# A change to a kernel

A Trainium2 kernel in Tile. Each change is traced through the code before it is run; then its result is given, and at the end why.

## The inputs

From the reference program:

~~~python
D_MODEL = 1024
BATCH = 1
SEQ = 512
DEPTH = 2
DEC_BATCH = 8
DEC_SEQ = 1
PAST_LEN = 4096
PAGE_SIZE = 128
RET_HEADS = 4
RET_WIDTH = D_MODEL // 2
RET_DV = RET_WIDTH // RET_HEADS
RET_DK = RET_DV // 2
CONV_A_WIDTH = D_MODEL // 4
CONV_A_K = 31
CONV_C_WIDTH = D_MODEL - RET_WIDTH - CONV_A_WIDTH
CONV_C_K = 3
MIX_WIDTH = RET_WIDTH + CONV_A_WIDTH + CONV_C_WIDTH
IN_SPLITS = (RET_HEADS * RET_DK, RET_HEADS * RET_DK, RET_WIDTH, RET_WIDTH,
             CONV_A_WIDTH, CONV_A_WIDTH, CONV_C_WIDTH, CONV_C_WIDTH, CONV_C_WIDTH)
IN_WIDTH = sum(IN_SPLITS)
D_FF = ((8 * D_MODEL // 3 + 255) // 256) * 256
RET_CHUNK = 128
ROPE_BASE = 10000.0
EPS = 1e-6
kernel_name = "hybrid_retention_conformer_shortconv_decoder_step"
_drawn_inputs = setup_inputs
def setup_inputs(seed: int = 0) -> dict:
    key = jax.random.key(seed)
    ks = jax.random.split(key, 24)
    f32 = jnp.float32
    n = lambda k, shape, s: (jax.random.normal(k, shape, f32) * s)
    return {
        "x_prompt": n(ks[0], (BATCH, SEQ, D_MODEL), 1.0),
        "x_sample": n(ks[1], (DEC_BATCH, DEC_SEQ, D_MODEL), 1.0),
        "c_prompt": n(ks[2], (BATCH, D_MODEL), 1.0),
        "c_sample": n(ks[3], (DEC_BATCH, D_MODEL), 1.0),
        "state_ret": n(ks[4], (DEPTH, DEC_BATCH, RET_HEADS, RET_DK, RET_DV), 0.5),
        "state_conv_a": n(ks[5], (DEPTH, DEC_BATCH, CONV_A_K - 1, CONV_A_WIDTH), 0.5),
        "state_conv_c": n(ks[6], (DEPTH, DEC_BATCH, CONV_C_K - 1, CONV_C_WIDTH), 0.5),
        "ada_w": n(ks[7], (DEPTH, D_MODEL, 6 * D_MODEL), 0.5 * D_MODEL ** -0.5),
        "ada_b": n(ks[8], (DEPTH, 6 * D_MODEL), 0.01),
        "norm_pre_mix": 1.0 + n(ks[9], (DEPTH, D_MODEL), 0.05),
        "norm_post_mix": 1.0 + n(ks[10], (DEPTH, D_MODEL), 0.05),
        "norm_pre_ffn": 1.0 + n(ks[11], (DEPTH, D_MODEL), 0.05),
        "norm_post_ffn": 1.0 + n(ks[12], (DEPTH, D_MODEL), 0.05),
        "w_in": n(ks[13], (DEPTH, D_MODEL, IN_WIDTH), D_MODEL ** -0.5),
        "w_out": n(ks[14], (DEPTH, MIX_WIDTH, D_MODEL), MIX_WIDTH ** -0.5),
        "ret_gn_g": 1.0 + n(ks[15], (DEPTH, RET_WIDTH), 0.05),
        "conv_a_w": n(ks[16], (DEPTH, CONV_A_K, CONV_A_WIDTH), CONV_A_K ** -0.5),
        "conv_a_b": n(ks[17], (DEPTH, CONV_A_WIDTH), 0.01),
        "conv_a_ln_g": 1.0 + n(ks[18], (DEPTH, CONV_A_WIDTH), 0.05),
        "conv_a_ln_b": n(ks[19], (DEPTH, CONV_A_WIDTH), 0.01),
        "conv_c_w": n(ks[20], (DEPTH, CONV_C_K, CONV_C_WIDTH), CONV_C_K ** -0.5),
        "ffn_w1": n(ks[21], (DEPTH, D_MODEL, D_FF), D_MODEL ** -0.5),
        "ffn_w3": n(ks[22], (DEPTH, D_MODEL, D_FF), D_MODEL ** -0.5),
        "ffn_w2": n(ks[23], (DEPTH, D_FF, D_MODEL), D_FF ** -0.5),
    }
def setup_inputs(seed=0):
    import zlib
    import numpy as np
    out = dict(_drawn_inputs(seed))
    spreads = {}
    factors = {'norm_post_ffn': 2.734,
     'ret_gn_g': 4.195,
     'conv_a_b': 8.0,
     'conv_a_ln_g': 5.775,
     'conv_a_ln_b': 8.0}
    for name, (base, spread) in spreads.items():
        noise = np.random.default_rng([zlib.crc32(name.encode()), seed]).standard_normal(out[name].shape)
        drawn = base * np.exp(spread * noise) if base else spread * noise
        out[name] = __import__('jax').numpy.asarray(drawn.astype(out[name].dtype))
    for name, factor in factors.items():
        out[name] = (out[name] * factor).astype(out[name].dtype)
    return out
~~~

## The kernel

This version passes the check below. Parts that the changes do not touch are left out, as marked.

~~~python
import heapq
from contextlib import ExitStack
import concourse.bass as bass
import concourse.tile as tile
from concourse import mybir
from concourse._compat import with_exitstack
F32 = mybir.dt.float32
F32R = mybir.dt.float32r
AF = mybir.ActivationFunctionType
ALU = mybir.AluOpType
AX = mybir.AxisListType
PSUM = bass.MemoryType.PSUM
DEPTH = 2
D = 1024
KT = 8
T = 520
HW = 260
NP_ = 512
NB = 8
NF = 22
EPS = 1e-6
PAR = {}
# ... lines 23 to 27 left out
NPAR = _o
CON = {}
# ... lines 30 to 33 left out
NCON = _o
Q0, K0, V0, G0, AV0, AG0, CB0, CC0, CX0 = 0, 2, 4, 8, 12, 14, 16, 18, 20
class Bg:
    def __init__(self, gen):
        self.gen = gen
        self.done = False
        self.wake = 0.0
class Clock:
    def __init__(self):
        self.now = 0.0
        self.heap = []
        self.seq = 0
    def start(self, gen, delay=0.0):
        b = Bg(gen)
        self._push(b, delay)
        return b
    def _push(self, b, delay):
        b.wake = self.now + delay
        self.seq += 1
        heapq.heappush(self.heap, (b.wake, self.seq, b))
    def _step(self, b):
        try:
            d = next(b.gen)
            self._push(b, 0.0 if d is None else d)
        except StopIteration:
            b.done = True
    def adv(self, dt):
        self.now += dt
        while self.heap and self.heap[0][0] <= self.now:
            _, _, b = heapq.heappop(self.heap)
            if not b.done:
                self._step(b)
    def force(self, b, cond=None):
        while not b.done and not (cond and cond()):
            self.heap = [e for e in self.heap if e[2] is not b]
            heapq.heapify(self.heap)
            self._step(b)
@with_exitstack
def hybrid_decoder_kernel(ctx: ExitStack, tc: tile.TileContext, xT, cT, st_ret, st_ca, st_cc, ada0, ada_w, w_in, w_out,
# ... lines 73 to 75 left out
    V, S, G, PE = nc.vector, nc.scalar, nc.gpsimd, nc.tensor
    mult, add, sub = ALU.mult, ALU.add, ALU.subtract
    cp = ctx.enter_context(tc.tile_pool(name="cp", bufs=1))
    lp = ctx.enter_context(tc.tile_pool(name="lp", bufs=1))
    sp = ctx.enter_context(tc.tile_pool(name="sp", bufs=1))
    pp = ctx.enter_context(tc.tile_pool(name="pp", bufs=8, space=PSUM))
    ctx.enter_context(tc.manual_schedule())
    ck = Clock()
    uid = [0]
    def nm(s):
        uid[0] += 1
        return f"{s}{uid[0]}"
    def slot(dt=F32, shape=(128, 2, T)):
        return sp.tile(list(shape), dt, tag="s", bufs=22, name=nm("s"))
    def tmp():
        return sp.tile([128, HW], F32, tag="t", bufs=9, name=nm("t"))
    def bank():
        return pp.tile([128, 512], F32, tag="ps", name=nm("ps"))
    def mm(out, lhsT, rhs, start, stop, cost=0.0):
        PE.matmul(out, lhsT, rhs, start=start, stop=stop, skip_group_check=True)
        ck.now += cost
    def tr(out, in_, n):
        PE.transpose(out, in_, ident[:n, :n])
        ck.now += 0.2
    def dma(out, in_):
        nc.sync.dma_start(out=out, in_=in_)
    cin = cp.tile([128, KT, 9], F32, name="cin")
    dma(cin, cT)
    con = cp.tile([128, NCON], F32, name="con")
    dma(con, con_d)
    par = []
    for l in range(DEPTH):
        p = cp.tile([128, NPAR], F32, name=f"par{l}")
        dma(p, par_d[l])
        par.append(p)
    def cc(name):
        a, b = CON[name]
        return con[:, a:b]
    ident, cenx = cc("ident"), cc("cen")
    cen = cenx[:, 0:128]
    epsb = cp.tile([128, 1], F32, name="epsb")
    V.memset(epsb, EPS)
    dummy = cp.tile([128, 1], F32, name="dummy")
    sc = cp.tile([128, KT, 32], F32, name="sc")
    V.memset(sc, 0.0)
    S.activation(out=sc[:, :, 0:9], in_=cin, func=AF.Silu)
    one1024 = cp.tile([128, 128], F32, name="one1024")
    G.memset(one1024, 1.0 / 1024)
    one128 = cp.tile([128, 128], F32, name="one128")
    G.memset(one128, 1.0 / 128)
    one256 = cp.tile([128, 128], F32, name="one256")
    G.memset(one256, 1.0 / 256)
    sel = cp.tile([128, 512], F32R, name="sel")
    for h in range(4):
        V.tensor_copy(out=sel[:, h * 128:(h + 1) * 128], in_=ident[:, 32 * h:32 * h + 1].to_broadcast([128, 128]))
    def ars_table():
        S.activation(out=dummy, in_=epsb, func=AF.Abs_reciprocal_sqrt, bias=epsb)
    def silu_table():
        S.activation(out=dummy, in_=epsb, func=AF.Silu)
    X = cp.tile([128, KT, T], F32, name="X")
    def pr(l, name, i=None):
        a, b = PAR[name]
        return par[l][:, a:b] if i is None else par[l][:, a + i:a + i + 1]
    gneg = []
    for l in range(DEPTH):
        a, b = PAR["g_pre_mix"][0], PAR["ln_g"][1]
        g = cp.tile([128, b - a], F32, name=f"gneg{l}")
        V.tensor_scalar(out=g, in0=par[l][:, a:b], scalar1=-0.5, scalar2=None, op0=mult)
        gneg.append(g)
    def gn(l, name, i=None):
        a, b = PAR[name]
        o = PAR["g_pre_mix"][0]
        return gneg[l][:, a - o:b - o] if i is None else gneg[l][:, a - o + i:a - o + i + 1]
    modT = [cp.tile([128, 48, 9], F32, name=f"modT{l}") for l in range(DEPTH)]
    cf = [{n: cp.tile([128, KT, 9], F32, name=f"cf_{n}{l}") for n in ("Bm", "Am", "Bf", "Af")} for l in range(DEPTH)]
    def raw_tile():
        return sp.tile([128, 1024], F32, tag="raw", bufs=3, name=nm("raw"))
    def ada(l, g, gap):
        ps = None
        pend = None
        for k in range(KT + 1):
            nxt = None
            if k < KT:
                nxt = []
                for u in range(2):
                    r = slot(F32, (128, 1024))
                    c0 = g * 2048 + u * 1024
                    dma(r, ada_w[l, k * 128:(k + 1) * 128, c0:c0 + 1024])
                    nxt.append(r)
            if pend is not None:
                if ps is None:
                    ps = bank()
                for c in range(4):
                    mm(ps[32 * c:32 * c + 32, :], sc[:, k - 1, :], pend[c // 2][:, (c % 2) * 512:(c % 2) * 512 + 512],
                       k == 1, k == KT, 0.235)
            pend = nxt
            yield gap
        ms = slot()
        msf = ms.rearrange("p a b -> p (a b)")
        S.copy(out=msf[:, 0:512], in_=ps)
        yield 1.5
        pt = bank()
        for b in range(4):
            tr(pt[:, b * 128:(b + 1) * 128], msf[:, b * 128:(b + 1) * 128], 128)
        yield 0.5
        ab = pr(l, "ada_b")[:, g * 16:(g + 1) * 16]
        for c in range(4):
            V.tensor_tensor(
                out=modT[l][:, g * 16 + c * 4:g * 16 + c * 4 + 4, :],
                in0=pt.rearrange("p (b r) -> p b r", b=4)[:, :, c * 32:c * 32 + 9],
                in1=ab[:, c * 4:c * 4 + 4].unsqueeze(2).to_broadcast([128, 4, 9]), op=add)
    def coef(l, which, ms=slice(0, KT)):
        m = modT[l]
        n = ms.stop - ms.start
        if which in ("Bm", "Bf"):
            s0, gname = (8, "g_pre_mix") if which == "Bm" else (32, "g_pre_ffn")
            V.scalar_tensor_tensor(out=cf[l][which][:, ms, :], in0=m[:, s0 + ms.start:s0 + ms.stop, :], scalar=1.0,
                                   in1=gn(l, gname)[:, ms].unsqueeze(2).to_broadcast([128, n, 9]), op0=add, op1=mult)
        else:
            s0, gname = (16, "g_post_mix") if which == "Am" else (40, "g_post_ffn")
            V.tensor_tensor(out=cf[l][which], in0=m[:, s0:s0 + 8, :],
                            in1=gn(l, gname).unsqueeze(2).to_broadcast([128, KT, 9]), op=mult)
    def cols(h):
        return slice(h * HW, (h + 1) * HW)
    def npr(h):
        return HW if h == 0 else NP_ - HW
    def newton(ps_ap, y0, t2):
        S.activation(out=y0, in_=ps_ap, func=AF.Abs_reciprocal_sqrt, bias=epsb)
        yield 0.7
        V.tensor_tensor(out=t2, in0=y0, in1=y0, op=mult)
        V.scalar_tensor_tensor(out=t2, in0=ps_ap, scalar=EPS, in1=t2, op0=add, op1=mult)
        V.scalar_tensor_tensor(out=y0, in0=t2, scalar=-3.0, in1=y0, op0=add, op1=mult)
    class SumSq:
        def __init__(self):
            self.a = [None, None]
            self.n = 0
        def square(self, src):
            q = tmp()
            S.activation(out=q, in_=src, func=AF.Square)
            return q
        def accum(self, q):
            i = self.n % 2
            if self.a[i] is None:
                self.a[i] = q
            else:
                (V if i == 1 else G).tensor_tensor(out=self.a[i], in0=self.a[i], in1=q, op=add)
            self.n += 1
        def rstd(self, wait):
            yield wait
            V.tensor_tensor(out=self.a[1], in0=self.a[0], in1=self.a[1], op=add)
            yield 0.7
            ps = bank()
            mm(ps[:, :HW], one1024, self.a[1], True, True, 0.44)
            yield 0.3
            y0, t2 = self.a
            yield from newton(ps[:, :HW], y0, t2)
            self.r = y0
    def h_tile():
        return sp.tile([128, KT, 2, HW], F32R, tag="hh", bufs=2, name=nm("H"))
    def h_sample(l, H, r, B, sh0, ms):
        n = npr(1)
        w = ms.stop - ms.start
        Bt, md = cf[l][B], modT[l]
        us = tmp()
        us3 = us[:, 0:8 * w].rearrange("p (a b) -> p a b", a=w)
        V.tensor_tensor(out=us3, in0=X[:, ms, NP_:T], in1=Bt[:, ms, 1:9], op=mult)
        V.tensor_tensor(out=us3, in0=us3, in1=r[:, n:HW].unsqueeze(1).to_broadcast([128, w, NB]), op=mult)
        V.tensor_tensor(out=us3, in0=us3, in1=md[:, sh0 + ms.start:sh0 + ms.stop, 1:9], op=add)
        V.tensor_copy(out=H[:, ms, 0, n:HW], in_=us3)
        V.tensor_tensor(out=H[:, ms, 1, n:HW], in0=us3, in1=H[:, ms, 0, n:HW], op=sub)
    def h_u(l, h, H, r, B, sh0, m):
        n = npr(h)
        c0 = h * HW
        u = tmp()
        V.scalar_tensor_tensor(out=u[:, :n], in0=X[:, m, c0:c0 + n], scalar=cf[l][B][:, m, 0:1], in1=r[:, :n],
                               op0=mult, op1=mult)
        S.activation(out=H[:, m, 0, :n], in_=u[:, :n], func=AF.Identity, bias=modT[l][:, sh0 + m, 0:1])
        return u
    def h_lo(l, h, H, sh0, m, u):
        n = npr(h)
        V.scalar_tensor_tensor(out=H[:, m, 1, :n], in0=u[:, :n], scalar=modT[l][:, sh0 + m, 0:1],
                               in1=H[:, m, 0, :n], op0=add, op1=sub)
    def pre_h(l, h, H, r, B, sh0, prog):
        if h == 1:
            h_sample(l, H, r, B, sh0, slice(0, KT))
        us = {}
        for t in range(KT + 1):
            if t < KT:
                us[t] = h_u(l, h, H, r, B, sh0, t)
            if t:
                h_lo(l, h, H, sh0, t - 1, us.pop(t - 1))
                prog[0] = t
            yield 0.8
    def post_tile(l, h, r, A, Y, m):
        n = npr(h)
        c0 = h * HW
        z = tmp()
        V.scalar_tensor_tensor(out=z[:, :n], in0=Y[:, h, m, :n], scalar=cf[l][A][:, m, 0:1], in1=r[:, :n],
                               op0=mult, op1=mult)
        (G if m % 2 == 0 else V).tensor_tensor(out=X[:, m, c0:c0 + n], in0=X[:, m, c0:c0 + n], in1=z[:, :n], op=add)
    def post_sample(l, r, A, Y):
        n = npr(1)
        zs = tmp()
        zs3 = zs[:, 0:64].rearrange("p (a b) -> p a b", a=KT)
        V.tensor_tensor(out=zs3, in0=Y[:, 1, :, n:HW], in1=cf[l][A][:, :, 1:9], op=mult)
        V.tensor_tensor(out=zs3, in0=zs3, in1=r[:, n:HW].unsqueeze(1).to_broadcast([128, KT, NB]), op=mult)
        V.tensor_tensor(out=X[:, :, NP_:T], in0=X[:, :, NP_:T], in1=zs3, op=add)
    class Chain:
        def __init__(self, l, h, ss, A, Y, nxt):
            self.prog = [0]
            self.H = None
            self.bg = ck.start(self.run(l, h, ss, A, Y, nxt))
        def run(self, l, h, ss, A, Y, nxt):
            yield from ss.rstd(0.9)
            r = ss.r
            yield 0.0
            if h == 1:
                post_sample(l, r, A, Y)
            if nxt is None:
                for m in range(KT):
                    post_tile(l, h, r, A, Y, m)
                    if m % 2 == 1:
                        dma(yT[:, m - 1:m + 1, cols(h)], X[:, m - 1:m + 1, cols(h)])
                    yield 0.5
                return
            s2 = SumSq()
            q = {}
            for t in range(KT + 2):
                if t < KT:
                    post_tile(l, h, r, A, Y, t)
                if 0 <= t - 1 < KT:
                    q[t - 1] = s2.square(X[:, t - 1, cols(h)])
                if 0 <= t - 2:
                    s2.accum(q.pop(t - 2))
                yield 0.6
            yield from s2.rstd(0.6)
            nl, B, sh0 = nxt
            self.H = h_tile()
            yield from pre_h(nl, h, self.H, s2.r, B, sh0, self.prog)
        def need(self, k=KT - 1):
            ck.force(self.bg, lambda: self.prog[0] > k)
    specs = []
    def spec(src, n=8, tag="w"):
        specs.append((src, n, tag))
        return len(specs) - 1
    raws, units = {}, {}
    nraw, nunit = [0], [0]
    def ensure_raw(i):
        while nraw[0] <= min(i, len(specs) - 1):
            src, n, tag = specs[nraw[0]]
            r = raw_tile()
            dma(r[:, :n * 128], src)
            raws[nraw[0]] = r
            nraw[0] += 1
    wlive = [0]
    def free_unit(key):
        i = U[key]
        del units[i]
        if specs[i][2] == "w":
            wlive[0] -= 1
    def ensure_unit(i, must=0):
        while nunit[0] <= min(i, len(specs) - 1):
            j = nunit[0]
            _, n, tag = specs[j]
            if tag == "w":
                if wlive[0] == 4 and j > must:
                    return
                assert wlive[0] < 4
                wlive[0] += 1
            ensure_raw(j)
            raw = raws.pop(j)
            w = n * 128
            if tag == "w":
                hi = sp.tile([128, 1024], F32R, tag="w", bufs=8, name=nm("wh"))
                lo = sp.tile([128, 1024], F32R, tag="w", bufs=8, name=nm("wl"))
            else:
                hi, lo = slot(F32R, (128, 1024)), slot(F32R, (128, 1024))
            S.copy(out=hi[:, :w], in_=raw[:, :w])
            V.tensor_tensor(out=lo[:, :w], in0=raw[:, :w], in1=hi[:, :w], op=sub)
            units[j] = (hi, lo)
            nunit[0] += 1
            ensure_raw(j + 3)
    def mm3(ps, unit, j, hi, lo, first, last):
        w = slice(j * 128, (j + 1) * 128)
        mm(ps[:, :HW], unit[0][:, w], hi, first, False)
        mm(ps[:, :HW], unit[0][:, w], lo, False, False)
        mm(ps[:, :HW], unit[1][:, w], hi, False, last)
        ck.adv(0.3325)
    def split(dst_hi, dst_lo, src):
        S.copy(out=dst_hi, in_=src)
        V.tensor_tensor(out=dst_lo, in0=src, in1=dst_hi, op=sub)
    class Mixing:
        def __init__(self, l):
            self.l = l
            self.st = {}
            self.mix = [None] * 8
            self.sg = {}
            self.jobs = []
            self.mixjobs = {}
        def mixt(self, i):
            if self.mix[i] is None:
                self.mix[i] = slot(F32R)
            return self.mix[i]
        def go(self, gen, delay=0.0):
            b = ck.start(gen, delay)
            self.jobs.append(b)
            return b
        def begin(self):
            l = self.l
            self.ut, self.ba = [], []
            for t in range(2):
                s = slot(F32, (128, 1040))
                self.ut.append(s)
                b = s[:, 544:544 + 248].rearrange("p (b k) -> p b k", b=NB)
                self.ba.append(b)
                G.memset(s[:, 0:30], 0.0)
                dma(b[:, :, 0:30], st_ca[l, :, t])
            self.bc = lp.tile([128, 2, NB, 3], F32, tag="bc", name=nm("bc"))
            dma(self.bc[:, :, :, 0:2], st_cc[l])
            self.st["ua"] = slot()
        def begin_qk(self):
            self.rope = slot()
            dma(self.rope, rope_d)
        def begin_ret(self):
            self.dec = slot(F32, (128, 1040))
            dma(self.dec[:, 0:768], dec_d)
        def conv_a(self):
            l = self.l
            ua = self.st["ua"]
            for t in range(2):
# ... lines 406 to 422 left out
                if t == 0:
                    while "u1" not in self.st:
                        yield 0.5
                yield 1.0
            for h in range(2):
# ... lines 428 to 431 left out
                yield 1.2
                ps = bank()
                mm(ps[:, :HW], one256, s, True, True, 0.44)
                yield 0.8
                V.tensor_tensor(out=d, in0=d, in1=ps[:, :HW].unsqueeze(1).to_broadcast([128, 2, HW]), op=sub)
                yield 0.7
                q0, q1 = tmp(), tmp()
# ... lines 439 to 441 left out
                yield 2.2
                pv = bank()
                mm(pv[:, :HW], one256, q0, True, True, 0.44)
                yield 0.5
                yield from newton(pv[:, :HW], q0, q1)
                yield 0.8
                for t in range(2):
# ... lines 449 to 452 left out
                    yield 0.9
                    V.tensor_tensor(out=self.mixt(4 + t)[:, 1, cs], in0=d[:, t], in1=self.mixt(4 + t)[:, 0, cs], op=sub)
        def rope_job(self, which):
            src = self.st[which]
            c, s = self.rope[:, 0], self.rope[:, 1]
            x1, x2 = src[:, 0], src[:, 1]
            tt = slot()
            ro = slot()
            n = slot()
            for i in range(2):
                G.tensor_tensor(out=tt[:, 0], in0=x1, in1=s if i else c, op=mult)
                G.tensor_tensor(out=tt[:, 1], in0=x2, in1=c if i else s, op=mult)
                G.tensor_tensor(out=ro[:, i], in0=tt[:, 0], in1=tt[:, 1], op=add if i else sub)
                yield 4.0
                for h in range(4):
# ... lines 468 to 470 left out
        def ret(self):
            l, st = self.l, self.st
            while "qn" not in st or "kn" not in st:
                yield 0.5
            yield 2.0
# ... lines 476 to 479 left out
            ks = lp.tile([8, 256], F32, tag="ks", name=nm("ks"))
            vs = lp.tile([8, 512], F32, tag="vs", name=nm("vs"))
            qb = lp.tile([128, 2, NB, 2], F32, tag="qb", name=nm("qb"))
            G.memset(qb, 0.0)
            for j in range(2):
                pj = slice(64 * j, 64 * j + 64)
                G.tensor_copy(out=qb[pj, :, :, j], in_=qn[pj, :, NP_:T])
            qd = slot()
            for hp in range(2):
                G.tensor_tensor(out=qd[:, hp, 0:NP_].rearrange("p (c n) -> p c n", c=4),
                                in0=qn[:, hp, 0:NP_].rearrange("p (c n) -> p c n", c=4),
                                in1=rdec[:, hp].unsqueeze(1).to_broadcast([128, 4, 128]), op=mult)
            kt = slot(F32, (128, 4, 256))
            for c in range(4):
                cs = slice(c * 128, (c + 1) * 128)
# ... lines 495 to 594 left out
            SS = [slot(F32, (128, NB, 128)) for _ in range(2)]
            for hp in range(2):
                dma(SS[hp], st_ret[l, :, hp])
            for hp in range(2):
                bd = [slot(F32, (128, NB, 128)) for _ in range(2)]
                for j in range(2):
                    h = 2 * hp + j
# ... lines 602 to 605 left out
                for b2 in range(2):
                    ps = bank()
                    for j in range(2):
                        h = 2 * hp + j
# ... lines 610 to 615 left out
                dma(o_ret_s[l, :, hp], SS[hp])
            po = bank()
            for hp in range(2):
                for b in range(NB):
# ... lines 620 to 625 left out
            yield 0.5
            pd = bank()
            mm(pd[:, 0:32], cen, os[:, 0:32], True, True, 0.1)
            S.activation(out=os[:, 32:64], in_=pd[:, 0:32], func=AF.Square)
            yield 0.5
            pv = bank()
            mm(pv[:, 0:32], one128, os[:, 32:64], True, True, 0.1)
            yield from newton(pv[:, 0:32], os[:, 64:96], os[:, 96:128])
            for h in range(4):
                cs = slice(h * 8, h * 8 + 8)
                V.scalar_tensor_tensor(out=st["o"][h // 2][:, h % 2, NP_:T], in0=pd[:, cs], scalar=gn(l, "gn_g", h),
                                       in1=os[:, 64 + h * 8:72 + h * 8], op0=mult, op1=mult)
            yield 0.5
            while "gdone" not in st:
                yield 0.5
            for h in range(4):
# ... lines 642 to 644 left out
                yield 0.9
                V.tensor_tensor(out=self.mixt(h)[:, 1, :], in0=o, in1=self.mixt(h)[:, 0, :], op=sub)
                yield 0.6
        def oc(self, t, h, o):
            cs = cols(h)
            S.copy(out=self.mixt(6 + t)[:, 0, cs], in_=o)
            yield 0.5
            V.tensor_tensor(out=self.mixt(6 + t)[:, 1, cs], in0=o, in1=self.mixt(6 + t)[:, 0, cs], op=sub)
        def done(self, m, h, ps):
            l, st, sg = self.l, self.st, self.sg
            p = ps[:, :HW]
# ... lines 656 to 658 left out
            if AG0 <= m < AG0 + 2:
                s = tmp()
                S.activation(out=s, in_=p, func=AF.Sigmoid)
                sg[m - AG0, h] = s
            elif AV0 <= m < AV0 + 2:
                t = m - AV0
                s = sg.pop((t, h))
                V.tensor_tensor(out=self.ut[t][:, 30 + c0:30 + c0 + n], in0=ps[:, :n], in1=s[:, :n], op=mult)
                if h == 1:
                    V.tensor_tensor(out=self.ba[t][:, :, 30], in0=ps[:, n:HW], in1=s[:, n:HW], op=mult)
                    st[f"u{t}"] = 1
                    if t == 0:
                        self.go(self.conv_a(), 0.7)
            elif m < V0:
                w, i = ("q", m) if m < K0 else ("k", m - K0)
                if w not in st:
                    st[w] = slot()
                S.copy(out=st[w][:, i, cs], in_=p)
                if i == 1 and h == 1:
                    self.go(self.rope_job(w), 0.7)
            elif m < G0:
                i = m - V0
                if i == 0 and h == 0:
                    st["v"] = [slot(), slot()]
                    self.begin_ret()
                    self.go(self.ret())
                S.copy(out=st["v"][i // 2][:, i % 2, cs], in_=p)
                if i == 3 and h == 1:
                    st["vdone"] = 1
            elif m < AV0:
                i = m - G0
                if i == 0 and h == 0:
                    st["g"] = [slot(), slot()]
                S.activation(out=st["g"][i // 2][:, i % 2, cs], in_=p, func=AF.Silu)
                if i == 3 and h == 1:
                    st["gdone"] = 1
            elif m >= CX0:
                t = m - CX0
                s = tmp()
                S.copy(out=s, in_=p)
                sg["x", t, h] = s
            elif m >= CC0:
                t = m - CC0
                if t == 0 and h == 0:
                    st["z"] = slot()
                    st["zc"] = slot()
                    G.memset(st["z"][:, :, 0:2], 0.0)
                s = sg.pop(("x", t, h))
                z, bc = st["z"], self.bc
                V.tensor_tensor(out=z[:, t, 2 + c0:2 + c0 + n], in0=ps[:, :n], in1=s[:, :n], op=mult)
                if h == 1:
                    V.tensor_tensor(out=bc[:, t, :, 2], in0=ps[:, n:HW], in1=s[:, n:HW], op=mult)
                    w = lambda j: pr(l, "cc_w", t * 3 + j)
                    a, asm = st["zc"][:, t, 0:NP_], st["zc"][:, t, NP_:T]
                    V.tensor_scalar(out=a, in0=z[:, t, 0:NP_], scalar1=w(0), scalar2=None, op0=mult)
                    V.tensor_scalar(out=asm, in0=bc[:, t, :, 0], scalar1=w(0), scalar2=None, op0=mult)
                    for j in range(1, 3):
                        V.scalar_tensor_tensor(out=a, in0=z[:, t, j:j + NP_], scalar=w(j), in1=a, op0=mult, op1=add)
                        V.scalar_tensor_tensor(out=asm, in0=bc[:, t, :, j], scalar=w(j), in1=asm, op0=mult, op1=add)
                    dma(o_cc_p[l, :, t], z[:, t, 512:514])
                    dma(o_cc_s[l, :, t], bc[:, t, :, 1:3])
            else:
                t = m - CB0
                o = tmp()
                V.tensor_tensor(out=o, in0=p, in1=st["zc"][:, t, cs], op=mult)
                self.go(self.oc(t, h, o), 0.0)
    ORDER = [AG0, AV0, AG0 + 1, AV0 + 1, Q0, Q0 + 1, K0, K0 + 1, V0, V0 + 1, V0 + 2, V0 + 3,
             G0, G0 + 1, G0 + 2, G0 + 3, CX0, CC0, CX0 + 1, CC0 + 1, CB0, CB0 + 1]
    WLAG = 6
    FLAG = 3
    def y_tile():
        return sp.tile([128, 2, KT, HW], F32, tag="hh", bufs=2, name=nm("Y"))
    def evac_y(Y, ss, m, h, ps):
        if m == KT - 1:
            ss.accum(ss.square(ps[:, :HW]))
            S.copy(out=Y[:, h, m, :], in_=ps[:, :HW])
        else:
            S.copy(out=Y[:, h, m, :], in_=ps[:, :HW])
            ss.accum(ss.square(ps[:, :HW]))
    U = {}
    for l in range(DEPTH):
        for i, m in enumerate(ORDER):
            U["in", l, i] = spec(w_in[l, m], tag="s" if l and i in (4, 5) else "w")
        for m in range(KT):
            U["out", l, m] = spec(w_out[l, m], tag="w" if m < 4 else "s")
        for i in range(NF):
            t = "s" if i in (2, 3) else "w"
            U["w1", l, i] = spec(w1[l, i], tag=t)
            U["w3", l, i] = spec(w3[l, i], tag=t)
        for m in list(range(KT)) + [6]:
            for u in range(3):
                n = min(8, NF - 8 * u)
                key = ("w2", l, m, u) if ("w2", l, m, u) not in U else ("w2b", l, m, u)
                U[key] = spec(w2[l, m, :, u * 1024:u * 1024 + n * 128], n=n)
    def unit(key, ahead=2):
        i = U[key]
        ensure_unit(i)
        ensure_unit(i + ahead, i)
        return units[i]
    pieces = {}
    def load_piece(q):
        for kk in range(4):
            t = slot(F32, (128, 2, 4, 128))
            dma(t.rearrange("p a b c -> p (a b c)"), ada0[q, :, kk * 1024:(kk + 1) * 1024])
            pieces[q, kk] = t
    load_piece(0)
    for h in range(2):
        dma(X[:, :, cols(h)], xT[:, :, cols(h)])
    ensure_raw(0)
    load_piece(1)
    ensure_raw(1)
    load_piece(2)
    ensure_raw(2)
    load_piece(3)
    mixer = Mixing(0)
    mixer.begin()
    ada_ps = {}
    def ada_mm(q, kk):
        if q not in ada_ps:
            ada_ps[q] = bank()
        t = pieces.pop((q, kk))
        for e in range(2):
            k = 2 * kk + e
            for c in range(4):
                mm(ada_ps[q][32 * c:32 * c + 32, 0:128], sc[:, k, :], t[:, e, c, :], k == 0, k == KT - 1)
    def ada_fin(q):
        ms = tmp()
        S.copy(out=ms[:, 0:128], in_=ada_ps.pop(q)[:, 0:128])
        pt = bank()
        tr(pt[:, 0:128], ms[:, 0:128], 128)
        p3 = pt[:, 0:128].rearrange("p (j w r) -> p w j r", j=2, w=2)
        for w in range(2):
            ab = pr(0, "ada_b")[:, w * 8 + 2 * q:w * 8 + 2 * q + 2]
            V.tensor_tensor(out=modT[0][:, w * 8 + 2 * q:w * 8 + 2 * q + 2, :], in0=p3[:, w, :, 0:9],
                            in1=ab.unsqueeze(2).to_broadcast([128, 2, 9]), op=add)
        coef(0, "Bm", slice(2 * q, 2 * q + 2))
    H = [h_tile(), h_tile()]
    def h_pair(q):
        h_sample(0, H[1], rs[1], "Bm", 0, slice(2 * q, 2 * q + 2))
        us = {}
        for m in (2 * q, 2 * q + 1):
            for h in range(2):
                us[m, h] = h_u(0, h, H[h], rs[h], "Bm", 0, m)
        for m in (2 * q, 2 * q + 1):
            for h in range(2):
                h_lo(0, h, H[h], 0, m, us[m, h])
    for kk in range(4):
        ada_mm(0, kk)
    ars_table()
    rs = []
    for h in range(2):
        ss = SumSq()
        for m in range(KT):
            ss.accum(ss.square(X[:, m, cols(h)]))
        for _ in ss.rstd(0):
            pass
        rs.append(ss.r)
    ada_fin(0)
    h_pair(0)
    first = [(i, h) for i in range(3) for h in range(2)]
    accs = {}
    for j in range(3):
        ensure_unit(j)
    for q in range(4):
        if q < 3:
            ada_mm(q + 1, 0)
            ada_mm(q + 1, 1)
        for e in range(2):
            k = 2 * q + e
            for i, h in first:
                if k == 0:
                    accs[i, h] = bank()
                mm3(accs[i, h], units[U["in", 0, i]], k, H[h][:, k, 0, :], H[h][:, k, 1, :], k == 0, k == KT - 1)
            if q < 3:
                ada_mm(q + 1, 2 + e)
        if q < 3:
            ada_fin(q + 1)
            h_pair(q + 1)
    for i in range(3):
        free_unit(("in", 0, i))
    for i, h in first:
        mixer.done(ORDER[i], h, accs.pop((i, h)))
    def ada_job(l, gs, gap):
        for g in gs:
            yield from ada(l, g, gap)
    ada0_bg = ck.start(ada_job(0, (1, 2), 6.0), 5.0)
    chains = None
    def layer(l, H, mixer, chains):
        hneed = (lambda h, k: chains[h].need(k)) if chains else (lambda h, k: None)
        def hx(h):
            return chains[h].H if chains else H[h]
        def w_in_block(i, h):
            ps = bank()
            u = unit(("in", l, i))
            for k in range(KT):
                hneed(h, k)
                mm3(ps, u, k, hx(h)[:, k, 0, :], hx(h)[:, k, 1, :], k == 0, k == KT - 1)
            if h == 1:
                free_unit(("in", l, i))
            mixer.done(ORDER[i], h, ps)
        if l == 0:
            jobs = [(i, h) for i in range(3, 22) for h in range(2)]
        else:
            mixer.begin()
            jobs = [(i, h) for h in range(2) for i in range(WLAG)]
            jobs += [(i, h) for i in range(WLAG, 22) for h in range(2)]
        for i, h in jobs:
            if ORDER[i] == Q0 and h == 0:
                mixer.begin_qk()
            w_in_block(i, h)
        if l == 0:
            ck.force(ada0_bg)
        coef(l, "Am")
        coef(l, "Bf")
        coef(l, "Af")
        for b in mixer.jobs:
            ck.force(b)
        mix = mixer.mix
        korder = [4, 5, 0, 1, 2, 3, 6, 7]
        Y = y_tile()
        ars_table()
        ch = []
        for h in range(2):
            ss = SumSq()
            for m in range(KT):
                ps = bank()
                u = unit(("out", l, m), 7 if h else min(2, 7 - m))
                for i, k in enumerate(korder):
                    mm3(ps, u, k, mix[k][:, 0, cols(h)], mix[k][:, 1, cols(h)], i == 0, i == KT - 1)
                if h == 1:
                    free_unit(("out", l, m))
                evac_y(Y, ss, m, h, ps)
            ch.append(Chain(l, h, ss, "Am", Y, (l, "Bf", 24)))
        F = {}
        jobs = [(i, h) for h in range(2) for i in range(FLAG)]
        jobs += [(i, h) for i in range(FLAG, NF) for h in range(2)]
        bg = None
        for i, h in jobs:
            if i not in F:
                F[i] = slot(F32R)
            pss = []
            for n, w in enumerate(("w1", "w3")):
                ps = bank()
                u = unit((w, l, i))
                for k in range(KT):
                    ch[h].need(k)
                    mm3(ps, u, k, ch[h].H[:, k, 0, :], ch[h].H[:, k, 1, :], k == 0, k == KT - 1)
                pss.append(ps)
                if h == 1:
                    free_unit((w, l, i))
                if n == 0:
                    s, f = tmp(), tmp()
                    S.activation(out=s, in_=ps[:, :HW], func=AF.Silu)
            V.tensor_tensor(out=f, in0=pss[1][:, :HW], in1=s, op=mult)
            def fsplit(i=i, h=h, f=f):
                S.copy(out=F[i][:, 0, cols(h)], in_=f)
                yield 0.5
                V.tensor_tensor(out=F[i][:, 1, cols(h)], in0=f, in1=F[i][:, 0, cols(h)], op=sub)
            fb = ck.start(fsplit(), 0.5)
            if i == 4 and h == 1 and l == 0:
                bg = ck.start(ada_job(1, (0, 1, 2), 3.3))
        ck.force(fb)
        if bg:
            ck.force(bg)
            coef(1, "Bm")
        ars_table()
        Y = y_tile()
        ss = [SumSq(), SumSq()]
        last = l == DEPTH - 1
        jobs = [(m, h) for m in range(6) for h in range(2)] + [(6, 0), (7, 0), (7, 1), (6, 1)]
        cnt = [0, 0]
        out = [None, None]
        for m, h in jobs:
            ps = bank()
            for u in range(3):
                key = ("w2b" if (m, h) == (6, 1) else "w2", l, m, u)
                un = unit(key, 1)
                for k in range(8 * u, min(NF, 8 * u + 8)):
                    mm3(ps, un, k % 8, F[k][:, 0, cols(h)], F[k][:, 1, cols(h)], k == 0, k == NF - 1)
                if h == 1 or m == 6:
                    free_unit(key)
            cnt[h] += 1
            if cnt[h] == KT:
                q = ss[h].square(ps[:, :HW])
                ss[h].accum(q)
                S.copy(out=Y[:, h, m, :], in_=ps[:, :HW])
                out[h] = Chain(l, h, ss[h], "Af", Y, None if last else (l + 1, "Bm", 0))
            else:
                S.copy(out=Y[:, h, m, :], in_=ps[:, :HW])
                ss[h].accum(ss[h].square(ps[:, :HW]))
        return out
    for l in range(DEPTH):
        if l:
            mixer = Mixing(l)
        chains = layer(l, H, mixer, chains)
    for c in chains:
        ck.force(c.bg)
_OUTS = [("yT", (128, KT, T)), ("o_ret_p", (DEPTH, 128, 256)), ("o_ca_p", (DEPTH, 128, 2, 30)),
         ("o_cc_p", (DEPTH, 128, 2, 2)), ("o_ret_s", (DEPTH, 128, 2, NB, 128)), ("o_ca_s", (DEPTH, 128, 2, NB, 30)),
         ("o_cc_s", (DEPTH, 128, 2, NB, 2))]
def _constants():
# ... lines 960 to 962 left out
    def put(name, v):
        a, b = CON[name]
        con[:v.shape[0], a:b] = v
# ... lines 966 to 986 left out
    rope = np.stack([np.tile(np.cos(ang).astype(f), (4, 1)), np.tile(np.sin(ang).astype(f), (4, 1))], 1)
    return con, np.ascontiguousarray(rope), dec
def kernel(**inputs):
    import numpy as np
    import concourse.bacc as bacc
    from concourse.bass_utils import run_bass_kernel_spmd
    a = {k: np.asarray(v) for k, v in inputs.items()}
    L = DEPTH
    def fm(v, n):
        return np.swapaxes(v.reshape(v.shape[0], n, 128), 1, 2)
    xa = np.concatenate([a["x_prompt"][0], a["x_sample"][:, 0]], 0)
    ca = np.concatenate([a["c_prompt"], a["c_sample"]], 0)
    wi = a["w_in"]
    qk = []
    for s in (0, 256):
        w = wi[:, :, s:s + 256].reshape(L, D, 4, 2, 32)
        qk.append(np.swapaxes(w, 2, 3).reshape(L, D, 256))
    wi = np.concatenate(qk + [wi[:, :, 512:]], 2)
    def tiles(w):
        l, kk, m = w.shape
        return w.reshape(l, kk // 128, 128, m // 128, 128).transpose(0, 3, 2, 1, 4).reshape(l, m // 128, 128, kk)
# ... lines 1008 to 1013 left out
    ins = {
# ... lines 1015 to 1020 left out
        "ada_w": a["ada_w"],
        "w_in": tiles(wi),
        "w_out": tiles(a["w_out"]),
        "w1": tiles(a["ffn_w1"]),
        "w3": tiles(a["ffn_w3"]),
        "w2": tiles(a["ffn_w2"]),
        "par_d": par, "con_d": con, "rope_d": rope, "dec_d": dec,
    }
    nc = bacc.Bacc("TRN2", target_bir_lowering=False, num_devices=1)
    arrays, args = {}, []
    for name, v in ins.items():
        v = np.ascontiguousarray(v)
        arrays[f"in_{name}_dram"] = v
        args.append(nc.dram_tensor(f"in_{name}_dram", v.shape, mybir.dt.from_np(v.dtype), kind="ExternalInput").ap())
    for name, shape in _OUTS:
        args.append(nc.dram_tensor(f"{name}_dram", shape, F32, kind="ExternalOutput").ap())
    with tile.TileContext(nc) as tc:
        hybrid_decoder_kernel(tc, *args)
    r = run_bass_kernel_spmd(nc, [arrays], core_ids=[0]).results[0]
# ... lines 1040 to 1050 left out
~~~

## The check

Each version is built for the chip and then run in the instruction-level simulator with its race detector on. The run must end, and the outputs must be finite and agree with the reference within bounds. A version can fail by a data race, a semaphore race, a deadlock, NaN or inf, wrong values, a read of memory that it has not written, or a refusal by the build. The simulator fills memory that was never written with NaN and refuses most reads of bytes that still belong to an earlier tile. Tile gives a tile its slot at its first write; tiles of one tag take their slots in the order in which the code first writes them, while other ready work may be reordered; a deadlock over slots is found when the kernel is built.

## Change 1, to the kernel above

~~~diff
--- before.py
+++ after.py
@@ -223,7 +223,7 @@
         def rstd(self, wait):
             yield wait
             V.tensor_tensor(out=self.a[1], in0=self.a[0], in1=self.a[1], op=add)
-            yield 0.7
+            yield 1.0
             ps = bank()
             mm(ps[:, :HW], one1024, self.a[1], True, True, 0.44)
             yield 0.3
@@ -307,27 +307,28 @@
                     q[t - 1] = s2.square(X[:, t - 1, cols(h)])
                 if 0 <= t - 2:
                     s2.accum(q.pop(t - 2))
-                yield 0.6
-            yield from s2.rstd(0.6)
+                yield 0.75
+            yield from s2.rstd(1.0)
             nl, B, sh0 = nxt
             self.H = h_tile()
             yield from pre_h(nl, h, self.H, s2.r, B, sh0, self.prog)
         def need(self, k=KT - 1):
             ck.force(self.bg, lambda: self.prog[0] > k)
     specs = []
-    def spec(src, n=8, tag="w"):
-        specs.append((src, n, tag))
+    def spec(src, n=8, tag="w", eng=None):
+        specs.append((src, n, tag, eng or V))
         return len(specs) - 1
     raws, units = {}, {}
     nraw, nunit = [0], [0]
     def ensure_raw(i):
         while nraw[0] <= min(i, len(specs) - 1):
-            src, n, tag = specs[nraw[0]]
+            src, n, tag, _ = specs[nraw[0]]
             r = raw_tile()
             dma(r[:, :n * 128], src)
             raws[nraw[0]] = r
             nraw[0] += 1
     wlive = [0]
+    hht = [None]
     def free_unit(key):
         i = U[key]
         del units[i]
@@ -336,7 +337,7 @@
     def ensure_unit(i, must=0):
         while nunit[0] <= min(i, len(specs) - 1):
             j = nunit[0]
-            _, n, tag = specs[j]
+            _, n, tag, eng = specs[j]
             if tag == "w":
                 if wlive[0] == 4 and j > must:
                     return
@@ -348,11 +349,18 @@
             if tag == "w":
                 hi = sp.tile([128, 1024], F32R, tag="w", bufs=8, name=nm("wh"))
                 lo = sp.tile([128, 1024], F32R, tag="w", bufs=8, name=nm("wl"))
+            elif tag == "s":
+                hi, lo = slot(F32R, (128, 1024)), slot(F32R, (128, 1024))
             else:
-                hi, lo = slot(F32R, (128, 1024)), slot(F32R, (128, 1024))
+                e = int(tag[1])
+                if e == 0:
+                    hht[0] = sp.tile([128, 4, 1024], F32R, tag="hh", bufs=2, name=nm("wq"))
+                hi, lo = hht[0][:, 2 * e], hht[0][:, 2 * e + 1]
             S.copy(out=hi[:, :w], in_=raw[:, :w])
-            V.tensor_tensor(out=lo[:, :w], in0=raw[:, :w], in1=hi[:, :w], op=sub)
-            units[j] = (hi, lo)
+            def low(hi=hi, lo=lo, raw=raw, w=w, eng=eng):
+                eng.tensor_tensor(out=lo[:, :w], in0=raw[:, :w], in1=hi[:, :w], op=sub)
+                yield 0.0
+            units[j] = (hi, lo, ck.start(low(), 1.3))
             nunit[0] += 1
             ensure_raw(j + 3)
     def mm3(ps, unit, j, hi, lo, first, last):
@@ -724,8 +732,9 @@
                 self.go(self.oc(t, h, o), 0.0)
     ORDER = [AG0, AV0, AG0 + 1, AV0 + 1, Q0, Q0 + 1, K0, K0 + 1, V0, V0 + 1, V0 + 2, V0 + 3,
              G0, G0 + 1, G0 + 2, G0 + 3, CX0, CC0, CX0 + 1, CC0 + 1, CB0, CB0 + 1]
-    WLAG = 6
-    FLAG = 3
+    WLAG = 8
+    FLAG = 4
+    KGRP = 4
     def y_tile():
         return sp.tile([128, 2, KT, HW], F32, tag="hh", bufs=2, name=nm("Y"))
     def evac_y(Y, ss, m, h, ps):
@@ -738,22 +747,24 @@
     U = {}
     for l in range(DEPTH):
         for i, m in enumerate(ORDER):
-            U["in", l, i] = spec(w_in[l, m], tag="s" if l and i in (4, 5) else "w")
+            early = l and i < WLAG
+            U["in", l, i] = spec(w_in[l, m], tag="s" if early and i >= 4 else "w", eng=G if early else V)
         for m in range(KT):
             U["out", l, m] = spec(w_out[l, m], tag="w" if m < 4 else "s")
         for i in range(NF):
-            t = "s" if i in (2, 3) else "w"
-            U["w1", l, i] = spec(w1[l, i], tag=t)
-            U["w3", l, i] = spec(w3[l, i], tag=t)
-        for m in list(range(KT)) + [6]:
+            for n, w in enumerate((w1, w3)):
+                j = 2 * i + n
+                U[("w1", "w3")[n], l, i] = spec(w[l, i], tag="s" if j < 3 or j == 7 else "w", eng=G if 3 <= j < 8 else V)
+        for m in range(KT):
             for u in range(3):
                 n = min(8, NF - 8 * u)
-                key = ("w2", l, m, u) if ("w2", l, m, u) not in U else ("w2b", l, m, u)
-                U[key] = spec(w2[l, m, :, u * 1024:u * 1024 + n * 128], n=n)
+                U["w2", l, m, u] = spec(w2[l, m, :, u * 1024:u * 1024 + n * 128], n=n,
+                                        tag=f"q{u}" if m == 6 and u < 2 else "w")
     def unit(key, ahead=2):
         i = U[key]
         ensure_unit(i)
         ensure_unit(i + ahead, i)
+        ck.force(units[i][2])
         return units[i]
     pieces = {}
     def load_piece(q):
@@ -841,33 +852,34 @@
     def ada_job(l, gs, gap):
         for g in gs:
             yield from ada(l, g, gap)
-    ada0_bg = ck.start(ada_job(0, (1, 2), 6.0), 5.0)
     chains = None
     def layer(l, H, mixer, chains):
         hneed = (lambda h, k: chains[h].need(k)) if chains else (lambda h, k: None)
         def hx(h):
             return chains[h].H if chains else H[h]
-        def w_in_block(i, h):
-            ps = bank()
-            u = unit(("in", l, i))
+        def w_in_group(js, h):
+            if any(ORDER[i] == Q0 for i in js) and h == 0:
+                mixer.begin_qk()
+            pss = [bank() for _ in js]
+            us = [unit(("in", l, i), 0 if len(js) > 1 else 2) for i in js]
             for k in range(KT):
                 hneed(h, k)
-                mm3(ps, u, k, hx(h)[:, k, 0, :], hx(h)[:, k, 1, :], k == 0, k == KT - 1)
-            if h == 1:
-                free_unit(("in", l, i))
-            mixer.done(ORDER[i], h, ps)
+                for ps, u in zip(pss, us):
+                    mm3(ps, u, k, hx(h)[:, k, 0, :], hx(h)[:, k, 1, :], k == 0, k == KT - 1)
+            for i, ps in zip(js, pss):
+                if h == 1:
+                    free_unit(("in", l, i))
+                mixer.done(ORDER[i], h, ps)
         if l == 0:
-            jobs = [(i, h) for i in range(3, 22) for h in range(2)]
+            jobs = [([i], h) for i in range(3, 22) for h in range(2)]
         else:
             mixer.begin()
-            jobs = [(i, h) for h in range(2) for i in range(WLAG)]
-            jobs += [(i, h) for i in range(WLAG, 22) for h in range(2)]
-        for i, h in jobs:
-            if ORDER[i] == Q0 and h == 0:
-                mixer.begin_qk()
-            w_in_block(i, h)
-        if l == 0:
-            ck.force(ada0_bg)
+            jobs = [(list(range(KGRP)), 0)] + [([i], 0) for i in range(KGRP, WLAG)] + [([i], 1) for i in range(WLAG)]
+            jobs += [([i], h) for i in range(WLAG, 22) for h in range(2)]
+        ada_bg = ck.start(ada_job(l, (1, 2), 6.0), 5.0 if l == 0 else 40.0)
+        for js, h in jobs:
+            w_in_group(js, h)
+        ck.force(ada_bg)
         coef(l, "Am")
         coef(l, "Bf")
         coef(l, "Af")
@@ -882,7 +894,7 @@
             ss = SumSq()
             for m in range(KT):
                 ps = bank()
-                u = unit(("out", l, m), 7 if h else min(2, 7 - m))
+                u = unit(("out", l, m), 3 if h == 0 else (7 if m >= 4 else 10 - m))
                 for i, k in enumerate(korder):
                     mm3(ps, u, k, mix[k][:, 0, cols(h)], mix[k][:, 1, cols(h)], i == 0, i == KT - 1)
                 if h == 1:
@@ -899,7 +911,9 @@
             pss = []
             for n, w in enumerate(("w1", "w3")):
                 ps = bank()
-                u = unit((w, l, i))
+                u = unit((w, l, i), 2 if i >= FLAG or h else (1 if i >= 2 else 0))
+                if h and i < FLAG:
+                    ensure_unit(U["w3", l, FLAG], 0)
                 for k in range(KT):
                     ch[h].need(k)
                     mm3(ps, u, k, ch[h].H[:, k, 0, :], ch[h].H[:, k, 1, :], k == 0, k == KT - 1)
@@ -916,7 +930,7 @@
                 V.tensor_tensor(out=F[i][:, 1, cols(h)], in0=f, in1=F[i][:, 0, cols(h)], op=sub)
             fb = ck.start(fsplit(), 0.5)
             if i == 4 and h == 1 and l == 0:
-                bg = ck.start(ada_job(1, (0, 1, 2), 3.3))
+                bg = ck.start(ada_job(1, (0,), 12.0))
         ck.force(fb)
         if bg:
             ck.force(bg)
@@ -925,17 +939,17 @@
         Y = y_tile()
         ss = [SumSq(), SumSq()]
         last = l == DEPTH - 1
-        jobs = [(m, h) for m in range(6) for h in range(2)] + [(6, 0), (7, 0), (7, 1), (6, 1)]
+        jobs = [(m, h) for m in range(6) for h in range(2)] + [(6, 0), (7, 0), (6, 1), (7, 1)]
         cnt = [0, 0]
         out = [None, None]
         for m, h in jobs:
             ps = bank()
             for u in range(3):
-                key = ("w2b" if (m, h) == (6, 1) else "w2", l, m, u)
+                key = ("w2", l, m, u)
                 un = unit(key, 1)
                 for k in range(8 * u, min(NF, 8 * u + 8)):
                     mm3(ps, un, k % 8, F[k][:, 0, cols(h)], F[k][:, 1, cols(h)], k == 0, k == NF - 1)
-                if h == 1 or m == 6:
+                if h == 1:
                     free_unit(key)
             cnt[h] += 1
             if cnt[h] == KT:
~~~

### Trace

1. Hunks in order.
- `rstd` and `Chain.run`: only yields alter (0.7 to 1.0, 0.6 to 0.75, 0.6 to 1.0), so emission points of background work shift.
- `spec`: a fourth field, the engine of the low-part subtraction.
- `ensure_unit`: tags `q0`/`q1` take quarters of one `hh` tile [128, 4, 1024]. The `lo` write moves into generator `low`, started with delay 1.3, and the unit becomes a triple.
- `WLAG` 8, `FLAG` 4, new `KGRP` 4.
- Specs: early `in` units of layer 1 on G, new tags for w1/w3, `w2b` dropped.
- `unit`: adds `ck.force(units[i][2])`.
- `layer`: grouped w_in blocks holding up to four banks, ada groups 1 and 2 run inside each layer, new look-ahead numbers for out and w1/w3, ada group 0 for layer 1, w2 order (6,1) before (7,1).

2. Engine legality of `low`. On G it reads `raw` and `hi` and writes `lo`, all SBUF. Of the memory spaces, the Trainium skill's GPSIMD reference bars only PSUM for this engine, and no PSUM operand is present. `eng or V` gives V where nothing is named. Legal.

3. When is `low` emitted? `Clock.start` calls `_push(b, delay)`, which sets `wake = now + 1.3` and pushes on the heap. It does not call `next`. The body runs only in `_step`, reached from `adv` or `force`. After `ensure_unit(j)` returns, `hi` is written but `lo` has no writer in the instruction stream. Every reader of `unit[1]` must therefore come after a force or enough `adv`.

4. Who reads `unit[1]`? `mm3` does: `mm(ps[:, :HW], unit[1][:, w], hi, False, last)`. Its callers are `w_in_group`, the out loop, the w1/w3 loop, the w2 loop and the opening block. The first four obtain the unit by `unit(...)`, which now forces the job. The opening block does not: it passes `units[U["in", 0, i]]` directly. Is a force hidden near it? No hunk touches that block, and the hunk offsets agree: +11 after the spec hunk, and +11 at `-841,33 +852,34`. Nothing is inserted between them.

5. Opening block by hand. `for j in range(3): ensure_unit(j)` emits units 0, 1, 2. Let the clock be N. No `ck.now` change happens in these calls, so the three jobs wake at N+1.3. All have tag `w`, so `wlive` goes to 3. Each takes `raws.pop(j)`, writes `hi` on ScalarE, and queues `low`.
Then q = 0: `ada_mm(1, 0)` and `ada_mm(1, 1)` call `mm` with cost 0.0, so `now` stays N and no `adv` occurs.
Then e = 0, k = 0, with `first` = (0,0), (0,1), (1,0), (1,1), (2,0), (2,1):
- (0,0): three matmuls, the third reading `units[0][1][:, 0:128]`; afterwards `ck.adv(0.3325)`, now N+0.3325.
- (0,1): reads lo of unit 0; now N+0.665.
- (1,0): reads lo of unit 1; now N+0.9975.
- (1,1): reads lo of unit 1; now N+1.33, at last at or past N+1.3, so the three `low` jobs are stepped and the subtractions emitted.
- (2,0): reads lo of unit 2, now written.
So four matmuls stand in the stream before the first write of the tile they read.

6. Could an earlier wake rescue it? `adv` is called only from `mm3`; before this block there has been no `mm3`. The `rstd` calls at h = 0, 1 are iterated by `for _ in ss.rstd(0): pass` with yields ignored, and `tr` and `mm` only add to `now`, before `ensure_unit`. The delay counts from the current `now`, so earlier additions give nothing. `ck.force` is not called before `layer`. Could the scheduler put the write ahead? Dependencies come from the traced order, and a read traced before the write cannot be a read-after-write. The tile has no slot until its first write, and its bytes hold nothing written for it. The later writes would instead be ordered behind the reads. The suspicion is followed to a failure.

7. What would the values be? If the read were allowed at all, the memory holds NaN and the three `accs` banks would carry it into layer 0. The read itself comes earlier than that and is the condition named by the check.

8. Middle trips: at k = 1 to 7, lo of units 0 to 2 is written, so only the first four of 48 `mm3` calls are affected. This does not soften the fault, since k = 0 starts every accumulation.

9. Raw slots. `ensure_raw(j + 3)` issues the DMA of raw j+3 before `low(j)` is emitted, with `bufs=3`. Raw j+3 wants raw j's slot, whose last reader is the pending `low(j)`. The DMA sits on the sync queue and `low` on V or G, so it waits until `low` finishes. A cycle could come from something ahead of `low(j)` in its queue that needs a DMA behind that one. In the opening none appears: the loads of X and pieces, and the state loads in `mixer.begin()`, are issued earlier. In later layers the state loads in left-out-adjacent code make this possible but not shown.

10. `hh` for `q0`, `q1`. At w2 in layer l, `Y = y_tile()` takes one of two slots; the other belonged to an earlier H or Y. Size is 4·1024·4 = 16384 bytes against 8·2·260·4 = 16640, so it fits. `hht[0]` is set at e = 0, reached before e = 1 in spec order, and both quarters are read by (6,0) and (6,1). The next `h_tile` in a `Chain` then waits for those reads, and (6,1) is now issued before (7,1). That closes here.

11. `wlive`. In layer 1 units 0 to 3 are `w`, giving 4, and 4 to 7 are `s`; units 0 to 3 are freed one by one at h = 1. `unit` for 8 comes after all frees. For w1/w3, j = 3, 4, 5, 6 are `w` (4 live), j = 0, 1, 2, 7 are `s`; at h = 1, i = 1 frees w3 of i = 1, before j = 8 is required. The `assert` holds.

12. Slots of `s` (22) rise with ada group loads in layer 1 and the extra `s` units. The total depends on left-out lines of `conv_a`, `ret` and `rope_job`, so it cannot be formed. It comes later in the code than step 5.

13. Weighing. The fault of steps 4 to 6 is certain on every schedule and is met in the opening of the kernel: PE reads `lo` of `in` units 0 and 1 before any instruction writes it. A slot deadlock later is possible only. The forecast is a refused read of memory never written for that tile, whether reported while building or in simulation; a plain NaN result is the less likely form.

Verdict before the run: it reads memory that it has not written, or goes out of bounds (chance of passing: 3 in 100).

### Result

The version read memory that it had not written, or went out of bounds.

~~~text
RuntimeError: Attempt to read data for sbuf tensor wl53_282 (id: 78) accessed memory that's uninitialized
~~~

## Trying a fix

Steps 4 to 6 found it: `wl53` in the message is a low-part tile of tag `w`, read by the opening `mm3` before its `low` job was stepped. A repair must emit each subtraction before the opening block; forcing after `ensure_unit(j)` does so, keeping the delay elsewhere.

~~~diff
--- before.py
+++ after.py
@@ -831,4 +831,5 @@
     for j in range(3):
         ensure_unit(j)
+        ck.force(units[j][2])
     for q in range(4):
         if q < 3:
~~~

The three opening `low` jobs now run on V straight after their `hi` copies, as before the change, and every other `mm3` caller goes through `unit`, which forces. The patch adds no tile. Around the out loop the `s` tiles reach 8 + 8 + 6 = 22, exactly the limit, and ada now also loads in layer 1 beside left-out users. A pass is somewhat more likely than not. Chance of passing: 66 in 100.

The patched version passed the check.

The pass confirms that the opening block no longer reads an unwritten low part; the patched version was not run on a chip. The patch cures the fault and gives up only the deferral of three opening subtractions. "A repair must emit each subtraction before the opening block" is too strict: unit 2 is first read after 1.33, when its job has been stepped. The pass shows no deadlock at the 22 slots; no hunk was tested alone.

## Why change 1 failed

The deciding rule is the check's: a matmul's read of its operand needs a write before it. Before the change, `ensure_unit` emitted the write of `lo` itself, so a direct use of `units[U["in", 0, i]]` was safe. By the code a chip would be harmed too (not run): the matmuls would take whatever bytes lie there, since the write is issued after them.

The trace in hindsight. The forecast was right. Steps 4 and 5 decided it, and the counts of steps 5 and 8 hold: 4 × 0.3325 = 1.33, and 6 × 8 = 48 calls.

Step 7 slips with "the three `accs` banks": `first` has six (i, h) pairs, so there are six banks, and the four of units 0 and 1 would take the NaN. Step 10 slips with "both quarters are read by (6,0) and (6,1)": two units, each with `hi` and `lo`, fill four quarters of the `hh` tile.

Steps 9 and 12 left open a cycle over raw slots and the `s` total, the latter resting on left-out lines. The failing run was built before it stopped at the read, and a deadlock over slots is found when the kernel is built, so neither is a deadlock in that version. The patched version keeps those lines and passed, so neither is a deadlock there.

To carry over. When a change turns an immediate write into a deferred job that an accessor forces, look for every reader that bypasses the accessor, and compare the delay with how far the emission clock moves before that reader.
